# A change to a kernel

A Trainium2 kernel in Tile for eight cores. Each change is traced through the code before it is run; then its result is given, and at the end why.

## The inputs

From the reference program:

~~~python
D_MODEL = 1024
BATCH = 1
SEQ = 1024
DEPTH = 1
CHUNK = 64
HEAD_DIM = 64
A_Q_HEADS = 8
A_KV_HEADS = 2
A_GROUP = A_Q_HEADS // A_KV_HEADS
A_WINDOW = 128
A_BAND = A_WINDOW // CHUNK
B_HEADS = 8
B_LEFT_CHUNKS = 8
B_BAND = B_LEFT_CHUNKS + 1
B_REL_CLIP = 256
T5_BUCKETS = 32
T5_MAX_DIST = 128
D_FF = 4 * D_MODEL
EPS = 1e-6
SCALE = HEAD_DIM ** -0.5
NEG = -1e30
A_Q_W = A_Q_HEADS * HEAD_DIM
A_KV_W = A_KV_HEADS * HEAD_DIM
B_W = B_HEADS * HEAD_DIM
MIX_W = A_Q_W + B_W
IN_W = A_Q_W + 2 * A_KV_W + 3 * B_W
kernel_name = "hybrid_swa_sink_chunked_relbias_block"
_drawn_inputs = setup_float32
def setup_float32(seed: int = 0) -> dict:
    key = jax.random.key(0)
    ks = jax.random.split(key, 14)
    f32 = jnp.float32
    nrm = lambda k, shp, sc: jax.random.normal(k, shp, f32) * sc
    return {
        "x": nrm(ks[0], (BATCH, SEQ, D_MODEL), 1.0),
        "w_in": nrm(ks[1], (DEPTH, D_MODEL, IN_W), D_MODEL ** -0.5),
        "b_in": nrm(ks[2], (DEPTH, IN_W), 0.02),
        "w_out": nrm(ks[3], (DEPTH, MIX_W, D_MODEL), MIX_W ** -0.5),
        "sinks": nrm(ks[4], (DEPTH, A_Q_HEADS), 0.5),
        "t5_bias": nrm(ks[5], (T5_BUCKETS, A_Q_HEADS), 0.2),
        "rel_table": nrm(ks[6], (DEPTH, 2 * B_REL_CLIP + 1, B_HEADS), 0.2),
        "g_pre_mix": 1.0 + nrm(ks[7], (DEPTH, D_MODEL), 0.05),
        "g_post_mix": 1.0 + nrm(ks[8], (DEPTH, D_MODEL), 0.05),
        "g_pre_mlp": 1.0 + nrm(ks[9], (DEPTH, D_MODEL), 0.05),
        "g_post_mlp": 1.0 + nrm(ks[10], (DEPTH, D_MODEL), 0.05),
        "w_up": nrm(ks[11], (DEPTH, D_MODEL, D_FF), D_MODEL ** -0.5),
        "w_down": nrm(ks[12], (DEPTH, D_FF, D_MODEL), D_FF ** -0.5),
    }
def setup_float32(seed=0):
    import zlib
    import numpy as np
    out = dict(_drawn_inputs(seed))
    spreads = {}
    factors = {'sinks': 8.0}
    for name, (base, spread) in spreads.items():
        noise = np.random.default_rng([zlib.crc32(name.encode()), seed]).standard_normal(out[name].shape)
        drawn = base * np.exp(spread * noise) if base else spread * noise
        out[name] = __import__('jax').numpy.asarray(drawn.astype(out[name].dtype))
    for name, factor in factors.items():
        out[name] = (out[name] * factor).astype(out[name].dtype)
    return out
def setup_inputs():
    return {k: jnp.asarray(v).astype(jnp.bfloat16) for k, v in setup_float32(0).items()}
~~~

## The kernel

This version passes the check below.

~~~python
from contextlib import ExitStack
import numpy as np
import ml_dtypes
import concourse.bass as bass
from concourse import mybir
from concourse.libnrt import PhysicalAddress, get_fabric
F32 = mybir.dt.float32
BF = mybir.dt.bfloat16
ACT = mybir.ActivationFunctionType
ALU = mybir.AluOpType
AX = ("core_a", "core_b", "hbm")
P = 128
NT = 8
EPS = 1e-6
NEG = -1e30
SEQ = """
dm0:b0 dm1:b1 dm16:b2 dm12:b3 dm14:b0 sq0 dm25:b1 dm15:b2 dm23:b3 sq1 rs0 pw0 dm21:b0 dm22:b1
xs0:xs0 sq2 dm8:b2 rs1 pw1 nT0:b3 gT:b0 mem sq3 emm:b1 ev0 dm17:b2 dm10:b2 gcp xs1:xs1 dm18:b3
dm6:b0 ecp bvm:b2 bT:b3 nT1:b0 rs3 wq4 wq6 dm7:b1 wq0 extA wq7 dm11:b1 wq3 bvc pw3 dm20:b1 wq2
dm4:b2 wq1 rs2 dm3:b1 wq5 pw2 xs3:xs0 dm2:b2 tbm:b1 ev1 nT3:b2 xs2:xs1 Qm0:b0 tbc wk7 wk5 wk2 wk6
dm19:b1 wk1 wk4 sq4 nT2:b1 wk0 wk3 bcp ev3 Vm0:b3 Qe0 rs4 ev2 pw4 sq6 Km0:b2 Ve0 xs4:xs0 sq7 rs6
tam:b0 nT4:b1 pw6 tac Qm1:b3 Ke0 xs6:xs1 sq5 rs7 ev4 pw7 S0:S0 nT6:b0 M0:sc0 Qe1 Vm1:b2 rs5 ev6 pw5
E0:pp0 xs7:xs0 S1:S1 xs5:xs1 Km1:b1 Ve1 M1:sc1 PT0:b3 Ke1 nT5:b0 PE0:pT0 E1:pp1 S3:S0 ev5 PV0:b2
nT7:b1 M3:sc0 OA0:ob0 Km2:b3 OB0 ev7 E3:pp0 PT1:b0 OT0 S2:S1 PE1:pT1 g2T:b1 MX0 PV1:b0 Ke2 M2:sc1
PT3:b2 OA1:ob1 Qm2:b3 OB1 PE3:pT0 E2:pp1 g2c OT1 PV3:b2 MX1 Vm3:b1 OA3:ob0 Qe2 OB3 PT2:b0 Ve3 OT3
S5:S0 PE2:pT1 S4:S1 M5:sc0 PV2:b3 Qm3:b1 OA2:ob1 OB2 MX3 E5:pp0 M4:sc1 OT2 xoT:b0 Vm2:b2 MX2 xoc
E4:pp1 sendA xg PT5:b3 Km3:b0 Qe3 Ve2 PE5:pT0 PT4:b1 Ke3 dm9:b2 PE4:pT1 PV5:b3 S7:S0 OA5:ob0 OB5
so1A:b0 M7:sc0 S6:S1 qa1A OT5 E7:pp0 so0A:b2 M6:sc1 PV4:b1 gg1A qa0A MX5 E6:pp1 yg1A PT7:b3 gg0A
ss1A:b0 yg0A ts1A PE7:pT0 dm5:b2 OA4:ob1 pw1_A PT6:b0 OB4 dg1A OT4 PV7:b2 PE6:pT1 rb1A:b3 OA7:ob0
OB7 MX4 PV6:b0 rh1A OT7 dm24:b1 OA6:ob1 OB6 MX7 dm13:b1 rh2A OT6 MX6 upA0:u0 re1A sendB re2A sq2A
upA2:u1 rlA0 usA0 so1B:b2 rlA2 usA2 so0B:b1 qa1B gg1B yg1B ss2A:b0 qa0B xtA:b3 ts2A gg0B ss1B:b2 xeA
ev2A upA3:u0 yg0B ts1B pw1_B dg1B rb1B:b0 rlA3 upA1:u1 rh1B usA3 rh2B re1B upB3:u0 rlA1 re2B usA1
sq2B upB0:u1 rlB3 usB3 upB1:u0 rlB0 usB0 dnA0 rlB1 usB1 upB2:u1 dnA1 rlB2 usB2 dnA3 dnA4 dnA2
dnB0:b3:b1 dnA5 dnB3 dnB5 dnA6 dnB4 dnA7 dnB2 fq1A fq0A fe1A fe0A fsA:b2 ft1A:b0 fmA dnB1 f21A fpA
fo1A ft0A:b2 dnB6 f20A fo0A fzA xtB:b0 fq0B dnB7 xeB fe0B ft0B:b2 fq1B ss2B:b0 f20B fe1B fsB:b2 ts2B
ev2B ft1B:b0 fmB fpB f21B fo1B fo0B fz1B fz0B
""".split()
def input_shard_spec():
    return {
        "sinks": (None, AX),
        "t5_bias": (None, AX),
        "rel_table": (None, None, AX),
    }
def _t5_onehot():
    starts = [0, 1, 2, 3, 4, 5, 6, 7, 8, 12, 16, 23, 32, 46, 64, 91]
    m = np.zeros((32, 448), np.float32)
    for i in range(319):
        rel = i - 191
        n = abs(rel)
        b = max(j for j in range(16) if starts[j] <= n)
        m[b + (16 if rel > 0 else 0), i] = 1.0
    m[2, 320:448] = 1.0
    return m.astype(ml_dtypes.bfloat16)
def _dst(arm, rank):
    base = arm.logical - arm.logical % 8
    n0 = arm.pa.phys - arm.pa.phys % 8
    for k in range(n0, n0 + 8):
        pa = PhysicalAddress.from_phys(k, node_id=arm.pa.node_id)
        if pa.to_logical() == base + rank:
            mask = get_fabric().get_dma_mask(arm.pa.rid, int(arm.pa.se_id), pa.rid, int(pa.se_id))
            return dict(pid=pa.pnc, routing_id=pa.rid, dma_engine_mask=mask)
    raise AssertionError
def _fused(arm, sem, pairs):
    far_mask, far, near = 0, [], []
    for rank, src, dst in pairs:
        d = _dst(arm, rank)
        end = bass.Dst(dst, rid=d["routing_id"], pnc=d["pid"], write_sem=sem.sem)
        if d["dma_engine_mask"] == 0xFFFF:
            near.append(([src], [end]))
        else:
            far_mask = d["dma_engine_mask"]
            far.append(([src], [end]))
    return [bass.RemoteDMATransfer(dma_engine_mask=far_mask, pieces=far),
            bass.RemoteDMATransfer(dma_engine_mask=0xFFFF ^ far_mask, pieces=near)]
def kernel(tc, ins, outs):
    nc = tc.nc
    x, w_in, b_in, w_out = ins["x"], ins["w_in"], ins["b_in"], ins["w_out"]
    w_up, w_down = ins["w_up"], ins["w_down"]
    out = outs[0]
    PSUM = bass.MemoryType.PSUM
    with tc.manual_schedule(), ExitStack() as es:
        cst = es.enter_context(tc.tile_pool(name="cst", bufs=1))
        wts = es.enter_context(tc.tile_pool(name="wts", bufs=1))
        dram = es.enter_context(tc.tile_pool(name="dram", bufs=1, space=bass.MemoryType.DRAM))
        mix_recv = [cst.tile([P, 8, 64], BF, name=f"mix_recv{s}") for s in range(2)]
        c1 = ExitStack()
        cc = c1.enter_context(tc.collective(
            replica_groups=[list(range(8))], shared_outs=[m[:] for m in mix_recv], sems=2))
        x_sb = wts.tile([P, NT, 1024], BF, name="x_sb")
        w_out_sb = wts.tile([P, 8, 1024], BF, name="w_out_sb")
        w_up_sb = wts.tile([P, 8, 4096], BF, name="w_up_sb")
        w_dn_a = wts.tile([P, 16, 1024], BF, name="w_dn_a")
        st = es.enter_context(tc.tile_pool(name="st", bufs=1))
        ea = ExitStack()
        att = ea.enter_context(tc.tile_pool(name="att", bufs=1))
        wk = ea.enter_context(tc.tile_pool(name="wk", bufs=2))
        chain = []
        SYNC = mybir.DependencyInfo(mybir.DependencyClass.Sync, mybir.DependencyReason.DATA)
        def load(dst, src, window=4):
            d = nc.sync.dma_start(out=dst, in_=src)
            if len(chain) >= window:
                tc.add_manual_dep(d.ins, chain[-window].ins.name, SYNC, reason="load window")
            chain.append(d)
        t5c = cst.tile([32, 1], BF, name="t5c")
        oneh = cst.tile([32, 448], BF, name="oneh")
        idf_d = nc.inline_tensor(np.concatenate(
            [np.eye(P, dtype=np.float32), np.eye(P, dtype=np.float32)[::-1]], 1).astype(ml_dtypes.bfloat16), name="idf_c")
        oneh_d = nc.inline_tensor(_t5_onehot(), name="oneh_c")
        idf = cst.tile([P, 2 * P], BF, name="idf")
        ident, flip = idf[:, 0:P], idf[:, P:2 * P]
        xr = x[0, :, :].rearrange("(t p) d -> p t d", p=P)
        grow = cst.tile([8, P], BF, name="grow")
        grow2 = cst.tile([16, P], BF, name="grow2")
        rel = ins["rel_table"]
        padB = dram.tile([1, 512], BF, name="padB")
        r0 = rel[0, 0:1, :]
        TR = cst.tile([P, 576], BF, name="TR")
        mhalf = cst.tile([P, 2], F32, name="mhalf")
        nc.vector.memset(mhalf[:], -0.5)
        warm = cst.tile([P, 1], F32, name="warm")
        w_sb = att.tile([P, 8, 384], BF, name="w_sb")
        wir = w_in[0, :, :].rearrange("(k p) c -> p k c", p=P)
        wdst = w_sb[:, :, 128:384].rearrange("p k (a c) -> p k a c", a=2)
        bi = b_in[0, :]
        gb3 = cst.tile([3, P + 1], BF, name="gb3")
        nc.vector.memset(gb3[:], 0.0)
        x1T = [cst.tile([P, 4, 2, 64], BF, name=f"x1T{s}") for s in range(2)]
        zed = x1T[0][:].rearrange("p j h q -> p (j h q)")
        nc.vector.memset(zed, 0.0)
        load(x_sb[:, 0, :], xr[:, 0, :], 7)
        nc.scalar.dma_start(out=x_sb[:, 1, :], in_=xr[:, 1, :])
        load(idf[:], idf_d[:, :], 7)
        load(x_sb[:, 2, :], xr[:, 2, :], 7)
        nc.gpsimd.dma_start(out=x_sb[:, 3, :], in_=xr[:, 3, :])
        nc.gpsimd.dma_start(out=padB[:, 128:512], in_=rel[0, 0:384, :].rearrange("a b -> b a"))
        nc.gpsimd.dma_start(out=padB[0, 0:128].unsqueeze(1), in_=bass.AP(r0.tensor, r0.offset, [[0, 128], [1, 1]]))
        nc.gpsimd.dma_start(out=gb3[2:3, P:P + 1], in_=ins["sinks"][:, :])
        nc.scalar.activation(warm[:], mhalf[:, 0:1], ACT.Exp)
        nc.scalar.dma_start(out=t5c[:], in_=ins["t5_bias"][:, :])
        nc.scalar.dma_start(out=oneh[:], in_=oneh_d[:, :])
        nc.scalar.dma_start(out=grow[:], in_=ins["g_pre_mix"][0, :].rearrange("(k p) -> k p", p=P))
        pid = nc.sync.partition_id()
        c_q, c_k = pid * 64, (pid // 4) * 64
        for a in range(2):
            load(w_sb[:, :, a * 64:(a + 1) * 64], wir[:, :, bass.ds(c_q + a * 768, 64)], 7)
        load(gb3[0:1, 0:P].rearrange("o (a c) -> o a c", a=2),
             bi[0:1536].rearrange("(o a c) -> o a c", o=1, a=2)[:, :, bass.ds(c_q, 64)], 7)
        load(gb3[1:3, 0:64], bi[512:768].rearrange("(a c) -> a c", a=2)[:, bass.ds(c_k, 64)], 7)
        load(gb3[1:3, 64:128], bi[1280:2304].rearrange("(a c) -> a c", a=2)[:, bass.ds(c_q, 64)], 7)
        for a in range(2):
            load(wdst[:, :, a, 0:64], wir[:, :, bass.ds(c_k + 512 + a * 128, 64)], 7)
        pa_ = padB[:, :]
        load(TR[:, 0:384], bass.AP(pa_.tensor, pa_.offset + 1, [[1, P], [1, 384]]), 7)
        for a in range(2):
            load(wdst[:, :, a, 64:128], wir[:, :, bass.ds(c_q + 1280 + a * 512, 64)], 7)
        onesb = cst.tile([P, 1], BF, name="onesb")
        nc.vector.memset(onesb[:], 1.0)
        onesf = cst.tile([64, P], F32, name="onesf")
        nc.vector.memset(onesf[:], 1.0)
        xoT = cst.tile([P, 8, P], BF, name="xoT")
        hT = [cst.tile([P, 8, 64], BF, name=f"hT{s}") for s in range(2)]
        ps = es.enter_context(tc.tile_pool(name="ps", bufs=1, space=PSUM))
        esS = ExitStack()
        B = [ps.tile([P, 512], F32, name=f"B{i}") for i in range(4)]
        psS = esS.enter_context(tc.tile_pool(name="psS", bufs=1, space=PSUM))
        SB = [psS.tile([P, 1024], F32, name=f"SB{i}") for i in range(2)]
        xT = att.tile([P, 8, 1024], BF, name="xT")
        QA = att.tile([P, 1024], BF, name="QA")
        QB = att.tile([P, 1024], BF, name="QB")
        KT = att.tile([P, 1024], BF, name="KT")
        V = att.tile([P, NT, P], BF, name="V")
        mixT = [att.tile([P, 4 * P], BF, name=f"mixT{s}") for s in range(2)]
        scs = [att.tile([P, 897], F32, name=f"sc{i}") for i in range(2)]
        pps = [att.tile([P, 897], BF, name=f"pp{i}") for i in range(2)]
        xss = [att.tile([P, 1024], BF, name=f"xs{i}") for i in range(2)]
        pTs = [att.tile([P, 7, P], BF, name=f"pT{i}") for i in range(2)]
        obs = [att.tile([P, P], BF, name=f"ob{i}") for i in range(2)]
        e_sb = mixT[1][0:1, 0:320]
        x_own = x_sb[:, 0, :]
        ss = cst.tile([P, NT], F32, name="ss")
        rs0 = cst.tile([P, NT], F32, name="rs0")
        gv = cst.tile([P, 16], F32, name="gv")
        gv2 = cst.tile([P, 16], F32, name="gv2")
        g12 = cst.tile([P, 8], F32, name="g12")
        bq8 = cst.tile([P, 1], F32, name="bq8")
        bvb = cst.tile([P, P], BF, name="bvb")
        nsnk = cst.tile([P, 1], F32, name="nsnk")
        TB = cst.tile([P, 640], BF, name="TB")
        TA = cst.tile([P, 192], BF, name="TA")
        extA = dram.tile([1, 320], BF, name="extA")
        slot = {}
        def bank():
            return B[slot["b"][0]]
        def bank16():
            return bank()[:].bitcast(BF)
        def emm():
            keep["e"] = bank()
            nc.tensor.matmul(keep["e"][0:1, 0:320], t5c[:, :], oneh[:, 0:320], start=True, stop=True)
        def ecp():
            nc.vector.tensor_copy(e_sb, keep["e"][0:1, 0:320])
        def ext():
            nc.gpsimd.dma_start(out=extA[:, :], in_=e_sb)
            ea_ = extA[:, :]
            for t in range(4, NT):
                load(x_sb[:, t, :], xr[:, t, :], 6)
                if t == 5:
                    load(TR[:, 384:576], bass.AP(ea_.tensor, ea_.offset, [[1, P], [1, 192]]), 6)
            wo = w_out[0, :, :].rearrange("(b r p) d -> b p r d", b=2, p=64)
            wu = w_up[0, :, :].rearrange("(k p) f -> p k f", p=P)
            for b in range(2):
                for r in range(0, 8, 2):
                    load(w_out_sb[b * 64:(b + 1) * 64, r:r + 2, :], wo[b][:, r:r + 2, :])
            for i, g in enumerate(("g_post_mix", "g_pre_mlp")):
                load(grow2[i * 8:(i + 1) * 8, :], ins[g][0, :].rearrange("(k p) -> k p", p=P), 6)
            for a in range(2):
                load(x_own[a * 64:(a + 1) * 64, :], x[0, bass.ds(pid * 64 + a * 512, 64), :], 6)
            for g in range(4):
                for k in range(8):
                    load(w_up_sb[:, k, g * 1024:(g + 1) * 1024], wu[:, k, g * 1024:(g + 1) * 1024], 5)
            for k in range(16):
                load(w_dn_a[:, k, :], wd[:, k, :])
        wd = w_down[0, :, :].rearrange("(k p) d -> p k d", p=P)
        keep = {}
        def gT():
            keep["g"] = bank()[:, 0:4].bitcast(BF)
            nc.tensor.transpose(keep["g"], grow[:], idf[0:8, 0:8])
        def gcp():
            nc.vector.tensor_copy(gv[:, 0:8], keep["g"])
        def bT():
            keep["b3"] = bank()[:, 0:2].bitcast(BF)[:, 0:3]
            nc.tensor.transpose(keep["b3"], gb3[:, 0:P], idf[0:3, 0:3])
        def bcp():
            nc.vector.tensor_copy(gv[:, 8:11], keep["b3"])
            nc.vector.tensor_scalar(bq8[:], gv[:, 8:9], 0.125, None, ALU.mult)
        def g2T():
            keep["g2"] = bank()[:, 0:8].bitcast(BF)
            nc.tensor.transpose(keep["g2"], grow2[:], idf[0:16, 0:16])
        def g2c():
            nc.vector.tensor_copy(gv2[:], keep["g2"])
            nc.vector.tensor_tensor(g12[:], gv2[:, 0:8], gv2[:, 8:16], ALU.mult)
        def bvm():
            keep["bv"] = bank()
            nc.tensor.matmul(keep["bv"][:, 0:P + 1], oneh[0:3, 320:448], gb3[:], start=True, stop=True)
        def bvc():
            nc.vector.tensor_copy(bvb[:], keep["bv"][:, 0:P])
            nc.vector.tensor_scalar(nsnk[:], keep["bv"][:, P:P + 1], -1.0, None, ALU.mult)
        def tbm():
            keep["tb"] = bank()
            nc.tensor.matmul(keep["tb"][:, 0:384], flip, TR[:, 0:384], start=True, stop=True)
        def tbc():
            nc.vector.tensor_copy(TB[:, 256:640], keep["tb"][:, 0:384])
            nc.vector.tensor_copy(TB[:, 0:256], TB[:, 256:257].broadcast_to([P, 256]))
            nc.vector.memset(TB[0:64, 576:640], NEG)
            nc.vector.memset(TB[64:128, 0:64], NEG)
        def tam():
            keep["ta"] = bank()
            nc.tensor.matmul(keep["ta"][:, 0:192], flip, TR[:, 384:576], start=True, stop=True)
        def tac():
            nc.vector.tensor_copy(TA[:], keep["ta"][:, 0:192])
            nc.vector.memset(TA[0:64, 128:192], NEG)
            nc.vector.memset(TA[64:128, 0:64], NEG)
            for i in range(2):
                nc.vector.tensor_copy(scs[i][:, 896:897], nsnk[:])
        def mem():
            nc.gpsimd.memset(QA[64:128, :], 0.0)
            nc.gpsimd.memset(QB[0:64, :], 0.0)
            for i in range(2):
                nc.gpsimd.memset(pps[i][:, 640:704], 0.0)
        def wq(k):
            nc.vector.tensor_scalar(w_sb[:, k, 0:128], w_sb[:, k, 0:128], gv[:, k:k + 1], None, ALU.mult)
        def wk_(k):
            if k < 5:
                nc.vector.tensor_scalar(w_sb[:, k, 128:384], w_sb[:, k, 128:384], gv[:, k:k + 1], None, ALU.mult)
            else:
                nc.scalar.activation(w_sb[:, k, 128:384], w_sb[:, k, 128:384], ACT.Copy, scale=gv[:, k:k + 1])
        def sq(t):
            junk = wk.tile([P, 1024], BF, name="junk", bufs=1)
            nc.scalar.activation(junk[:], x_sb[:, t, :], ACT.Square, accum_out=ss[:, t:t + 1])
        def rs(t):
            nc.vector.tensor_scalar(rs0[:, t:t + 1], ss[:, t:t + 1], 1.0 / 1024, EPS, ALU.mult, ALU.add)
        def pw(t):
            nc.gpsimd.tensor_tensor(rs0[:, t:t + 1], rs0[:, t:t + 1], mhalf[:, 0:1], ALU.pow)
        def xs(t):
            keep["xs", t] = xss[slot["xs"][0]]
            nc.vector.tensor_scalar(keep["xs", t][:], x_sb[:, t, :], rs0[:, t:t + 1], None, ALU.mult)
        def nT(t):
            keep["nT", t] = bank16()
            for k in range(8):
                nc.tensor.transpose(keep["nT", t][:, k * P:(k + 1) * P], keep["xs", t][:, k * P:(k + 1) * P], ident)
        def ev(t):
            nc.vector.tensor_copy(xT[:, :, t * P:(t + 1) * P],
                                  keep["nT", t].rearrange("p (k q) -> p k q", k=8))
        def Qm(g):
            keep["Q", g] = bank()[:, 0:256]
            for k in range(8):
                nc.tensor.matmul(keep["Q", g], w_sb[:, k, 0:128], xT[:, k, g * 256:(g + 1) * 256],
                                 start=k == 0, stop=k == 7)
        def Qe(g):
            sl, pq = slice(g * 256, (g + 1) * 256), keep["Q", g]
            nc.scalar.activation(QA[0:64, sl], pq[0:64, :], ACT.Identity, bias=bq8[0:64, :], scale=0.125)
            nc.scalar.activation(QB[64:128, sl], pq[64:128, :], ACT.Identity, bias=bq8[64:128, :], scale=0.125)
        def Km(g):
            keep["K", g] = bank()[:, 0:256]
            for k in range(8):
                nc.tensor.matmul(keep["K", g], w_sb[:, k, 128:256], xT[:, k, g * 256:(g + 1) * 256],
                                 start=k == 0, stop=k == 7)
        def Ke(g):
            nc.scalar.activation(KT[:, g * 256:(g + 1) * 256], keep["K", g], ACT.Identity, bias=gv[:, 9:10])
        def Vm(g):
            keep["V", g] = bank()[:, 0:256]
            for i in range(2):
                t = 2 * g + i
                for k in range(8):
                    nc.tensor.matmul(keep["V", g][:, i * P:(i + 1) * P], xT[:, k, t * P:(t + 1) * P],
                                     w_sb[:, k, 256:384], start=k == 0, stop=k == 7)
        def Ve(g):
            nc.vector.tensor_tensor(V[:, 2 * g:2 * g + 2, :], keep["V", g].rearrange("p (i c) -> p i c", i=2),
                                    bvb[:].unsqueeze(1).broadcast_to([P, 2, P]), ALU.add)
        def S_(t):
            nk = min(t + 1, 5)
            o, k0 = (5 - nk) * P, (t - nk + 1) * P
            tok = slice(t * P, (t + 1) * P)
            S = keep["S", t] = SB[slot["S"][0]]
            if o < 512:
                nc.tensor.matmul(S[:, o:512], QB[:, tok], KT[:, k0:k0 + 512 - o], start=True, stop=True)
            nc.tensor.matmul(S[:, 512:640], QB[:, tok], KT[:, tok], start=True, stop=True)
            a0 = 704 if t > 0 else 768
            nc.tensor.matmul(S[:, a0:896], QA[:, tok], KT[:, t * P - (768 - a0):(t + 1) * P], start=True, stop=True)
            keep["o", t] = (nk, o, a0)
        def M_(t):
            nk, o, a0 = keep["o", t]
            S, sc = keep["S", t], scs[slot["sc"][0]]
            nm = wk.tile([P, 2], F32, name="nm", bufs=4)
            nc.vector.tensor_tensor_reduce(sc[:, o:640], S[:, o:640], TB[:, o:640], -1.0, 1e38,
                                           ALU.add, ALU.min, nm[:, 0:1])
            nc.vector.tensor_tensor_reduce(sc[:, a0:896], S[:, a0:896], TA[:, a0 - 704:192], -1.0, nsnk[:],
                                           ALU.add, ALU.min, nm[:, 1:2])
            keep["M", t] = (sc, nm)
        def E_(t):
            nk, o, a0 = keep["o", t]
            sc, nm = keep["M", t]
            pp = pps[slot["pp"][0]]
            r = wk.tile([P, 2], F32, name="rsum", bufs=4)
            nc.scalar.activation(pp[:, o:640], sc[:, o:640], ACT.Exp, bias=nm[:, 0:1], scale=-1.0, accum_out=r[:, 0:1])
            nc.scalar.activation(pp[:, a0:897], sc[:, a0:897], ACT.Exp, bias=nm[:, 1:2], scale=-1.0,
                                 accum_out=r[:, 1:2])
            keep["E", t] = (pp, r)
        def PT(t):
            nk, o, a0 = keep["o", t]
            pp = keep["E", t][0]
            tp = keep["PT", t] = bank16().rearrange("p (j q) -> p j q", j=8)
            for j in list(range(5 - nk, 5)) + ([5, 6] if t > 0 else [6]):
                nc.tensor.transpose(tp[:, j, :], pp[:, j * P:(j + 1) * P], ident)
        def PE_(t):
            nk = keep["o", t][0]
            tp, pT = keep["PT", t], pTs[slot["pT"][0]]
            if t > 0:
                nc.vector.tensor_copy(pT[:, 5 - nk:7, :], tp[:, 5 - nk:7, :])
            else:
                nc.vector.tensor_copy(pT[:, 4, :], tp[:, 4, :])
                nc.vector.tensor_copy(pT[:, 6, :], tp[:, 6, :])
            rr = wk.tile([P, 2], F32, name="rr", bufs=4)
            nc.vector.reciprocal(rr[:], keep["E", t][1][:])
            keep["pT", t] = (pT, rr)
        def PV(t):
            nk = keep["o", t][0]
            pT = keep["pT", t][0]
            po = keep["po", t] = bank()
            if t > 0:
                nc.tensor.matmul(po[:, 0:64], pT[:, 5, :], V[:, t - 1, 0:64], start=True, stop=False)
            nc.tensor.matmul(po[:, 0:64], pT[:, 6, :], V[:, t, 0:64], start=t == 0, stop=True)
            for j in range(5 - nk, 5):
                nc.tensor.matmul(po[:, 64:128], pT[:, j, :], V[:, t - 4 + j, 64:128], start=j == 5 - nk, stop=j == 4)
        def OA(t):
            if "ob" in slot:
                keep["ob", t] = obs[slot["ob"][0]]
            nc.scalar.activation(keep["ob", t][:, 0:64], keep["po", t][:, 0:64], ACT.Copy,
                                 scale=keep["pT", t][1][:, 1:2])
        def OB(t):
            nc.scalar.activation(keep["ob", t][:, 64:128], keep["po", t][:, 64:128], ACT.Copy,
                                 scale=keep["pT", t][1][:, 0:1])
        def OT(t):
            nc.tensor.transpose(keep["po", t][:, 128:192].bitcast(BF), keep["ob", t][:], ident)
        def MX(t):
            nc.vector.tensor_copy(mixT[t // 4][:, (t % 4) * P:(t % 4 + 1) * P],
                                  keep["po", t][:, 128:192].bitcast(BF))
        def send(s):
            for arm in tc.SwitchCoreId([mybir.EngineType.Pool], n=128):
                me = arm.logical % 8
                cc.remote_dma_fused(_fused(arm, cc.sems[s], [
                    (r, mixT[s][:, r * 64:(r + 1) * 64], mix_recv[s][:, me, :]) for r in range(8)]))
            cc.wait_inc(cc.sems[s], 64, acquire=[mix_recv[s][:]])
            if s == 1:
                c1.close()
        def xoT_():
            keep["xo"] = bank16()
            for k in range(8):
                nc.tensor.transpose(keep["xo"][:, k * P:(k + 1) * P], x_own[:, k * P:(k + 1) * P], ident)
        def xoc():
            nc.vector.tensor_copy(xoT[:], keep["xo"].rearrange("p (k q) -> p k q", k=8))
        def bcol(c):
            return c.unsqueeze(2).broadcast_to([P, c.shape[1], 64])
        ygs = [st.tile([P, 8, 64], F32, name=f"yg_{s}") for s in range(2)]
        ghs = [st.tile([P, 8, 64], F32, name=f"gh_{s}") for s in range(2)]
        sqs = [st.tile([P, 8, 64], BF, name=f"sq_{s}") for s in range(2)]
        rv = [st.tile([64, 1], F32, name=f"rv_{s}") for s in range(2)]
        dgs = [st.tile([64, 64], F32, name=f"dg_{s}") for s in range(2)]
        v2 = [st.tile([P, 2], F32, name=f"v2_{s}") for s in range(2)]
        xres = [st.tile([P, 512], BF, name=f"xr{i}") for i in range(2)]
        xgT = x_sb[:, 1, :].rearrange("p (k q) -> p k q", k=8)
        def xg():
            nc.vector.tensor_tensor(xgT, xoT[:], gv2[:, 8:16].unsqueeze(2).broadcast_to([P, 8, P]), ALU.mult)
        def so(s, h):
            y = keep["y", s, h] = bank()[:, 0:256].rearrange("p (m q) -> p m q", m=4)
            for m in range(4):
                c = (4 * h + m) * P
                for r in range(8):
                    nc.tensor.matmul(y[:, m, :], w_out_sb[:, r, c:c + P], mix_recv[s][:, r, :],
                                     start=r == 0, stop=r == 7)
        def qa(s, h):
            nc.scalar.activation(sqs[s][:, 4 * h:4 * h + 4, :], keep["y", s, h], ACT.Square)
        def gg(s, h):
            nc.vector.tensor_tensor(ghs[s][:, 4 * h:4 * h + 4, :], keep["y", s, h], bcol(g12[:, 4 * h:4 * h + 4]), ALU.mult)
        def yg(s, h):
            nc.vector.tensor_tensor(ygs[s][:, 4 * h:4 * h + 4, :], keep["y", s, h], bcol(gv2[:, 4 * h:4 * h + 4]), ALU.mult)
        def ss1(s):
            z = keep["z", s] = bank()
            for m in range(8):
                nc.tensor.matmul(z[0:64, 0:1], sqs[s][:, m, :], onesb[:], start=m == 0, stop=m == 7)
        def ts1(s):
            nc.vector.tensor_scalar(rv[s][:], keep["z", s][0:64, 0:1], 1.0 / 1024, EPS, ALU.mult, ALU.add)
        def pw1(s):
            nc.gpsimd.tensor_tensor(rv[s][:], rv[s][:], mhalf[0:64, 0:1], ALU.pow)
        def dg1(s):
            nc.vector.tensor_scalar(dgs[s][:], idf[0:64, 0:64], rv[s][:], None, ALU.mult)
        def rb1(s):
            keep["R", s] = bank()
            nc.tensor.matmul(keep["R", s][:, 0:64], onesf[:], dgs[s][:], start=True, stop=True)
        def R(s):
            return keep["R", s][:, 0:64].unsqueeze(1).broadcast_to([P, 8, 64])
        def rh1(s):
            nc.vector.tensor_tensor(ghs[s][:], ghs[s][:], R(s), ALU.mult)
        def rh2(s):
            nc.vector.tensor_tensor(hT[s][:], ghs[s][:], xgT[:, :, s * 64:(s + 1) * 64], ALU.add)
        def re1(s):
            nc.vector.tensor_tensor(ygs[s][:], ygs[s][:], R(s), ALU.mult)
        def re2(s):
            nc.vector.tensor_tensor(x1T[s][:].rearrange("p j h q -> p h j q"),
                                    ygs[s][:].rearrange("p (h j) q -> p h j q", h=2),
                                    xoT[:, :, s * 64:(s + 1) * 64].rearrange("p (h j) q -> p h j q", h=2), ALU.add)
        def sq2(s):
            nc.scalar.activation(sqs[s][:].rearrange("p m q -> p (m q)"), x1T[s][:].rearrange("p j h q -> p (j h q)"),
                                 ACT.Square)
        def ssum(z, sq):
            for h in range(2):
                for m in range(8):
                    nc.tensor.matmul(z[h * 64:(h + 1) * 64, 0:1], sq[:, m, :], onesb[:], start=m == 0, stop=m == 7)
        def ss2(s):
            keep["z2", s] = bank()
            ssum(keep["z2", s], sqs[s])
        def ts2(s):
            nc.vector.tensor_scalar(v2[s][:, 0:1], keep["z2", s][:, 0:1], 1.0 / 1024, EPS, ALU.mult, ALU.add)
        def ev2(s):
            nc.vector.scalar_tensor_tensor(v2[s][:, 1:2], v2[s][:, 0:1], EPS, v2[s][:, 0:1], ALU.mult, ALU.mult)
        late = {}
        def open_late():
            ea.close()
            esS.close()
            psL = es.enter_context(tc.tile_pool(name="psL", bufs=1, space=PSUM))
            late["u"] = [psL.tile([P, 512], F32, name=f"u{i}") for i in range(2)]
            late["ya"] = [psL.tile([P, 512], F32, name=f"ya{i}") for i in range(2)]
            mp = es.enter_context(tc.tile_pool(name="mp", bufs=1))
            late["mp"] = mp
            late["w_dn_b"] = mp.tile([P, 16, 1024], BF, name="w_dn_b")
            for k in range(16, 32):
                load(late["w_dn_b"][:, k - 16, :], wd[:, k, :])
            late["gb"] = mp.tile([P, 512], BF, name="gb")
            for a in range(2):
                nc.sync.dma_start(out=late["gb"][a * 64:(a + 1) * 64, :],
                                  in_=ins["g_post_mlp"][0, a * 512:(a + 1) * 512].partition_broadcast(64))
            late["ye"] = [mp.tile([P, 4, 2, 64], BF, name=f"ye{i}") for i in range(2)]
            late["sq"] = [mp.tile([P, 8, 64], BF, name=f"fsq{i}") for i in range(2)]
            late["t2"] = [w_out_sb[:, i, :].bitcast(F32) for i in range(2)]
            late["ob"] = [mp.tile([P, 512], BF, name="obA"), [mp.tile([P, 256], BF, name=f"obB{b}") for b in range(2)]]
            late["r3"] = [mp.tile([P, 1], F32, name=f"r3_{i}") for i in range(2)]
            late["uT"] = mp.tile([P, 32, P], BF, name="uT")
            late["ur"] = [mp.tile([P, 8, 64], F32, name=f"ur{i}") for i in range(2)]
        def up(s, g):
            if not late:
                open_late()
            u = keep["u", s, g] = late["u"][slot["u"][0]][:].rearrange("p (f q) -> p f q", f=8)
            keep["ur", s, g] = late["ur"][slot["u"][0]]
            for f in range(8):
                for k in range(8):
                    c = (g * 8 + f) * P
                    nc.tensor.matmul(u[:, f, :], w_up_sb[:, k, c:c + P], hT[s][:, k, :], start=k == 0, stop=k == 7)
        def rl(s, g):
            nc.scalar.activation(keep["ur", s, g][:], keep["u", s, g], ACT.Relu)
        def us(s, g):
            ur = keep["ur", s, g]
            nc.vector.tensor_tensor(late["uT"][:, g * 8:(g + 1) * 8, s * 64:(s + 1) * 64], ur[:], ur[:], ALU.mult)
        def dn(s, c):
            if c == 0:
                d = [i[:] for i in late["ya"]] if s == 0 else [B[i][:] for i in slot["b"]]
                keep["d", s] = [i[:, 0:256].rearrange("p (h j q) -> p h j q", h=2, j=2) for i in d]
            if s == 0 or c < 6:
                ks, js = range(4 * c, 4 * c + 4), range(4)
            else:
                ks, js = range(24, 32), range(2 * (c - 6), 2 * (c - 5))
            for k in ks:
                w = w_dn_a[:, k, :] if k < 16 else late["w_dn_b"][:, k - 16, :]
                for h in range(2):
                    for j in js:
                        m = 4 * h + j
                        nc.tensor.matmul(keep["d", s][j // 2][:, h, j % 2, :], w[:, m * P:(m + 1) * P],
                                         late["uT"][:, k, s * 64:(s + 1) * 64],
                                         start=k == 0 and m in (0, 2), stop=k == 31, skip_group_check=True)
        def xt(s):
            keep["xt", s] = bank()[:].bitcast(BF)[:, 0:512]
            for j in range(4):
                nc.tensor.transpose(keep["xt", s][:, j * P:(j + 1) * P], x1T[s][:, j, :, :].rearrange("p h q -> p (h q)"), ident)
        def xe(s):
            nc.scalar.copy(xres[s][:], keep["xt", s])
        def fq(s, b):
            nc.scalar.activation(late["sq"][s][:, 4 * b:4 * b + 4, :].rearrange("p (h j) q -> p h j q", h=2),
                                 keep["d", s][b], ACT.Square)
        def fe(s, b):
            nc.vector.tensor_copy(late["ye"][s][:, 2 * b:2 * b + 2, :, :].rearrange("p j h q -> p h j q"), keep["d", s][b])
        def ft(s, b):
            t = keep["ft", s, b] = bank()[:].bitcast(BF)[:, 0:256]
            for j in range(2):
                nc.tensor.transpose(t[:, j * P:(j + 1) * P],
                                    late["ye"][s][:, 2 * b + j, :, :].rearrange("p h q -> p (h q)"), ident)
        def fs(s):
            keep["fs", s] = bank()
            ssum(keep["fs", s], late["sq"][s])
        def f2(s, b):
            c = slice(b * 256, (b + 1) * 256)
            nc.vector.tensor_tensor(late["t2"][s][:, c], keep["ft", s, b], late["gb"][:, c], ALU.mult)
        def fm(s):
            nc.vector.tensor_scalar(late["r3"][s][:], keep["fs", s][:, 0:1], 1.0 / 1024, v2[s][:, 1:2], ALU.mult, ALU.add)
        def fp(s):
            nc.gpsimd.tensor_tensor(late["r3"][s][:], late["r3"][s][:], mhalf[:, 0:1], ALU.pow)
        def fo(s, b):
            c = slice(b * 256, (b + 1) * 256)
            nc.vector.scalar_tensor_tensor(late["ob"][0][:, c] if s == 0 else late["ob"][1][b][:], late["t2"][s][:, c], late["r3"][s][:], xres[s][:, c],
                                           ALU.mult, ALU.add)
        gather = [x_sb[:, :, 0:512], x_sb[:, :, 512:768], x_sb[:, :, 768:1024]]
        def fz(i):
            if "cc" not in late:
                late["cc"] = es.enter_context(tc.collective(
                    replica_groups=[list(range(8))], shared_outs=[x_sb[:]], sems=3))
            c = late["cc"]
            src = late["ob"][0] if i == 0 else late["ob"][1][i - 1]
            for arm in tc.SwitchCoreId([mybir.EngineType.Pool], n=128):
                c.remote_dma(gather[i][:, arm.logical % 8, :], src[:], remote_sem=c.sems[i], **_dst(arm, 0))
        def stores(i, engines):
            c = late["cc"]
            for arm in tc.SwitchCoreId([mybir.EngineType.Pool], n=128):
                if arm.logical % 8 == 0:
                    c.wait_inc(c.sems[i], 96, acquire=[gather[i]])
            outr = out[0, min(i, 1) * 512:(min(i, 1) + 1) * 512, :].rearrange("(r q) (h c) -> h q r c", q=64, h=2)
            if i > 0:
                outr = outr[:, :, :, (i - 1) * 256:i * 256]
            for h in range(2):
                engines[h].dma_start(out=outr[h], in_=gather[i][h * 64:(h + 1) * 64, :, :])
        def fzA():
            fz(0)
            stores(0, (nc.sync, nc.sync))
        def dm(_):
            nc.tensor.matmul(bank()[:], zed[:, 0:P], zed, start=True, stop=True)
        one = dict(emm=emm, ecp=ecp, extA=ext, gT=gT, gcp=gcp, g2T=g2T, g2c=g2c, bvm=bvm, bvc=bvc, tbm=tbm, tbc=tbc,
                   tam=tam, tac=tac, mem=mem, xoT=xoT_, xoc=xoc, xg=xg, bT=bT, bcp=bcp, fzA=fzA, fz0B=lambda: fz(1), fz1B=lambda: fz(2), sendA=lambda: send(0), sendB=lambda: send(1))
        num = dict(sq=sq, rs=rs, pw=pw, xs=xs, nT=nT, ev=ev, wq=wq, wk=wk_, Qm=Qm, Qe=Qe, Km=Km, Ke=Ke, Vm=Vm, Ve=Ve,
                   S=S_, M=M_, E=E_, PT=PT, PE=PE_, PV=PV, OA=OA, OB=OB, OT=OT, MX=MX)
        strm = dict(ss1=ss1, ts1=ts1, pw1_=pw1, dg1=dg1, rb1=rb1, rh1=rh1, rh2=rh2, re1=re1, re2=re2, sq2=sq2,
                    ss2=ss2, ts2=ts2, ev2=ev2, xt=xt, xe=xe, fs=fs, fm=fm, fp=fp)
        half = dict(so=so, qa=qa, gg=gg, yg=yg, fq=fq, fe=fe, ft=ft, f2=f2, fo=fo)
        mlp = dict(up=up, rl=rl, us=us, dn=dn)
        for item in SEQ:
            name, *slots = item.split(":")
            slot.clear()
            for a in slots:
                slot.setdefault(a[:-1], []).append(int(a[-1]))
            if name.startswith("dm"):
                dm(name)
            elif name in one:
                one[name]()
            elif name[:-1] in num:
                num[name[:-1]](int(name[-1]))
            elif name[:-2] in half and name[-2] in "01":
                half[name[:-2]]("AB".index(name[-1]), int(name[-2]))
            elif name[:-1] in strm:
                strm[name[:-1]]("AB".index(name[-1]))
            else:
                mlp[name[:-2]]("AB".index(name[-2]), int(name[-1]))
        stores(1, (nc.sync, nc.scalar))
        stores(2, (nc.sync, nc.scalar))
~~~

## The check

Each version is built for the chip and then run in the instruction-level simulator with its race detector on. The run must end, and the outputs must be finite and agree with the reference within bounds. A version can fail by a data race, a semaphore race, a deadlock, NaN or inf, wrong values, a read of memory that it has not written, or a refusal by the build. The simulator fills memory that was never written with NaN and refuses most reads of bytes that still belong to an earlier tile. Tile gives a tile its slot at its first write; tiles of one tag take their slots in the order in which the code first writes them, while other ready work may be reordered; a deadlock over slots is found when the kernel is built. The race detector takes semaphore waits and drains, with what follows from them, as order. Queue order serves between TensorE's matmuls and transposes, except in the row-tile case below; on another engine it does not order a compute instruction's write after an earlier compute instruction's read, whatever the distance. It also counts as data races, when nothing orders them, two engines on one PSUM bank and 32-partition quadrant, reads included; two matmuls from different row tiles of one tiling mode into one bank and quadrant; and two Pool instructions in which different Q7 cores both read or both write the same 16 partitions, the cores being counted from each operand's start partition. A wait on an engine's compute instruction covers its earlier compute instructions. Most reads of SBUF or PSUM bytes last written under another tensor's name are refused, padding included.

## Change 1, to the kernel above

~~~diff
--- before.py
+++ after.py
@@ -134,6 +134,8 @@
         nc.gpsimd.dma_start(out=x_sb[:, 3, :], in_=xr[:, 3, :])
         nc.gpsimd.dma_start(out=padB[:, 128:512], in_=rel[0, 0:384, :].rearrange("a b -> b a"))
         nc.gpsimd.dma_start(out=padB[0, 0:128].unsqueeze(1), in_=bass.AP(r0.tensor, r0.offset, [[0, 128], [1, 1]]))
+        for i, g in enumerate(("g_post_mix", "g_pre_mlp")):
+            nc.gpsimd.dma_start(out=grow2[i * 8:(i + 1) * 8, :], in_=ins[g][0, :].rearrange("(k p) -> k p", p=P))
         nc.gpsimd.dma_start(out=gb3[2:3, P:P + 1], in_=ins["sinks"][:, :])
         nc.scalar.activation(warm[:], mhalf[:, 0:1], ACT.Exp)
         nc.scalar.dma_start(out=t5c[:], in_=ins["t5_bias"][:, :])
@@ -203,17 +205,14 @@
             ea_ = extA[:, :]
             for t in range(4, NT):
                 load(x_sb[:, t, :], xr[:, t, :], 6)
-                if t == 5:
-                    load(TR[:, 384:576], bass.AP(ea_.tensor, ea_.offset, [[1, P], [1, 192]]), 6)
+            load(TR[:, 384:576], bass.AP(ea_.tensor, ea_.offset, [[1, P], [1, 192]]), 6)
+            for a in range(2):
+                load(x_own[a * 64:(a + 1) * 64, :], x[0, bass.ds(pid * 64 + a * 512, 64), :], 6)
             wo = w_out[0, :, :].rearrange("(b r p) d -> b p r d", b=2, p=64)
             wu = w_up[0, :, :].rearrange("(k p) f -> p k f", p=P)
             for b in range(2):
                 for r in range(0, 8, 2):
                     load(w_out_sb[b * 64:(b + 1) * 64, r:r + 2, :], wo[b][:, r:r + 2, :])
-            for i, g in enumerate(("g_post_mix", "g_pre_mlp")):
-                load(grow2[i * 8:(i + 1) * 8, :], ins[g][0, :].rearrange("(k p) -> k p", p=P), 6)
-            for a in range(2):
-                load(x_own[a * 64:(a + 1) * 64, :], x[0, bass.ds(pid * 64 + a * 512, 64), :], 6)
             for g in range(4):
                 for k in range(8):
                     load(w_up_sb[:, k, g * 1024:(g + 1) * 1024], wu[:, k, g * 1024:(g + 1) * 1024], 5)
@@ -546,31 +545,38 @@
             nc.vector.scalar_tensor_tensor(late["ob"][0][:, c] if s == 0 else late["ob"][1][b][:], late["t2"][s][:, c], late["r3"][s][:], xres[s][:, c],
                                            ALU.mult, ALU.add)
         gather = [x_sb[:, :, 0:512], x_sb[:, :, 512:768], x_sb[:, :, 768:1024]]
-        def fz(i):
+        def fz(ids):
             if "cc" not in late:
                 late["cc"] = es.enter_context(tc.collective(
                     replica_groups=[list(range(8))], shared_outs=[x_sb[:]], sems=3))
             c = late["cc"]
+            for arm in tc.SwitchCoreId([mybir.EngineType.Pool], n=128):
+                me = arm.logical % 8
+                for i in ids:
+                    src = late["ob"][0] if i == 0 else late["ob"][1][i - 1]
+                    c.remote_dma(gather[i][:, me, :], src[:], remote_sem=c.sems[i], **_dst(arm, 0 if me else 1))
+        def view(i):
+            v = out[0, min(i, 1) * 512:(min(i, 1) + 1) * 512, :].rearrange("(r q) (h c) -> h q r c", q=64, h=2)
+            return v if i == 0 else v[:, :, :, (i - 1) * 256:i * 256]
+        def own(i, eng):
             src = late["ob"][0] if i == 0 else late["ob"][1][i - 1]
-            for arm in tc.SwitchCoreId([mybir.EngineType.Pool], n=128):
-                c.remote_dma(gather[i][:, arm.logical % 8, :], src[:], remote_sem=c.sems[i], **_dst(arm, 0))
+            for h in range(2):
+                eng.dma_start(out=view(i)[h, :, 0, :], in_=src[h * 64:(h + 1) * 64, :])
         def stores(i, engines):
             c = late["cc"]
             for arm in tc.SwitchCoreId([mybir.EngineType.Pool], n=128):
-                if arm.logical % 8 == 0:
-                    c.wait_inc(c.sems[i], 96, acquire=[gather[i]])
-            outr = out[0, min(i, 1) * 512:(min(i, 1) + 1) * 512, :].rearrange("(r q) (h c) -> h q r c", q=64, h=2)
-            if i > 0:
-                outr = outr[:, :, :, (i - 1) * 256:i * 256]
+                if arm.logical % 8 < 2:
+                    c.wait_inc(c.sems[i], (80, 16)[arm.logical % 8], acquire=[gather[i]])
             for h in range(2):
-                engines[h].dma_start(out=outr[h], in_=gather[i][h * 64:(h + 1) * 64, :, :])
+                engines[h].dma_start(out=view(i)[h, :, 1:8, :], in_=gather[i][h * 64:(h + 1) * 64, 1:8, :])
         def fzA():
-            fz(0)
+            fz([0])
+            own(0, nc.sync)
             stores(0, (nc.sync, nc.sync))
         def dm(_):
             nc.tensor.matmul(bank()[:], zed[:, 0:P], zed, start=True, stop=True)
         one = dict(emm=emm, ecp=ecp, extA=ext, gT=gT, gcp=gcp, g2T=g2T, g2c=g2c, bvm=bvm, bvc=bvc, tbm=tbm, tbc=tbc,
-                   tam=tam, tac=tac, mem=mem, xoT=xoT_, xoc=xoc, xg=xg, bT=bT, bcp=bcp, fzA=fzA, fz0B=lambda: fz(1), fz1B=lambda: fz(2), sendA=lambda: send(0), sendB=lambda: send(1))
+                   tam=tam, tac=tac, mem=mem, xoT=xoT_, xoc=xoc, xg=xg, bT=bT, bcp=bcp, fzA=fzA, fz0B=lambda: None, fz1B=lambda: fz([1, 2]), sendA=lambda: send(0), sendB=lambda: send(1))
         num = dict(sq=sq, rs=rs, pw=pw, xs=xs, nT=nT, ev=ev, wq=wq, wk=wk_, Qm=Qm, Qe=Qe, Km=Km, Ke=Ke, Vm=Vm, Ve=Ve,
                    S=S_, M=M_, E=E_, PT=PT, PE=PE_, PV=PV, OA=OA, OB=OB, OT=OT, MX=MX)
         strm = dict(ss1=ss1, ts1=ts1, pw1_=pw1, dg1=dg1, rb1=rb1, rh1=rh1, rh2=rh2, re1=re1, re2=re2, sq2=sq2,
@@ -594,5 +600,7 @@
                 strm[name[:-1]]("AB".index(name[-1]))
             else:
                 mlp[name[:-2]]("AB".index(name[-2]), int(name[-1]))
+        own(1, nc.scalar)
+        own(2, nc.scalar)
         stores(1, (nc.sync, nc.scalar))
         stores(2, (nc.sync, nc.scalar))
~~~

### Trace

1. Hunks in order.
 - Preamble: two `nc.gpsimd.dma_start` calls fill `grow2[0:8]` and `grow2[8:16]`.
 - `ext`: the `TR[:, 384:576]` load moves after the loop over t, the `x_own` loads move ahead of the `w_out_sb` loads, and the two old `grow2` loads go.
 - `fz(ids)`: one arm may send several pieces. Ranks 1 to 7 send to rank 0, and rank 0 sends to rank 1. This touches `gather[i]` and `c.sems[i]`.
 - `view` and `own`: a core's own block is stored straight from `late["ob"]`.
 - `stores`: waits become 80 (rank 0) and 16 (rank 1), and only blocks 1:8 are read.
 - `fzA` calls `own(0, nc.sync)`; `fz0B` becomes empty; `fz1B` sends pieces 1 and 2.
 - Tail: `own(1)` and `own(2)` on the scalar queue.

2. `grow2`. It is created before the preamble as `cst.tile([16, P], BF)`, so the name exists. The source `ins[g][0, :].rearrange("(k p) -> k p", p=P)` is [8, 128] bf16, and each destination is [8, 128] bf16, so there is no cast and no shape mismatch. A DMA destination may start at partition 8. The first reader is `g2T`, traced much later, and both halves are written under the same name before it. The removed loads carried only window waits, and the read-after-write edge for `g2T` now comes from the Pool DMAs. The Pool neighbours are other DMAs into `padB` and `gb3`, which are disjoint bytes.

3. Order inside `ext`. Does `load(x_own...)` overwrite `x_sb[:, 0, :]` before its old readers are done? The readers of token tile 0 are `sq0` and `xs0`. In `SEQ`, `sq0` stands on the first line and `xs0:xs0` on the second, while `extA` comes after `wq7`. Both are traced before the load, so the write-after-read edges are recorded and Tile emits the waits. The later reader, `xoT_`, follows the load.

4. Can the sync queue now block itself? The new order is x_sb 4, 5, 6, 7, `TR`, `x_own` twice, then eight `w_out_sb` loads. `TR` waits for the Pool DMA into `extA`, which waits for `ecp`; that needs `emm`, fed by `t5c` and `oneh` on the scalar queue. `x_own` waits for `sq0` and `xs0`, which need tile 0 (already loaded), `rs0` and `pw0`. None of these needs a later sync load. The window edge always names `chain[-window]`, an earlier entry: the first `w_out_sb` load names the entry four back, x_sb 7. Every edge points backwards.

5. `TR[:, 384:576]` is read by `tam`, after `extA` in `SEQ`. `TR[:, 0:384]` was loaded earlier and is disjoint. The late move only delays `tam`.

6. Is 80 the right count? Let n ranks be near rank 0, itself included, with f engines in the far mask. The passing gather wait gives 16n + f(8-n) = 96. The passing mix exchange, where near transfers use `0xFFFF ^ far_mask`, gives n(16-f) + f(8-n) = 64. Subtracting gives nf = 32; then 2n + f = 16, so n = 4 and f = 8. Dropping rank 0's own send, whose mask is the full one, leaves 3·16 + 4·8 = 80. The constant matches `(80, 16)[0]`.

7. Is 16 right at rank 1? Rank 0 sends there with `_dst(arm, 1)`. The wait holds if rank 1 is one of the four near ranks. The Trainium skill's debugging page says that cores 2k and 2k+1 share an SEngine; the mapping from logical to physical numbers inside `to_logical` is not printed. With adjacent ranks on adjacent cores the mask is full and 16 arrive. If the pair were far, 8 would arrive and rank 1 would hang. The printed lines do not show `get_dma_mask`, so a small risk stays.

8. Waiting cycles between cores. In `fzA`, rank 0 issues its send on Pool and then waits for 80; rank 1 sends and then waits for 16; ranks 2 to 7 send without waiting. Each send precedes its core's wait. For pieces 1 and 2, both sends come in one arm before either wait. No send depends on another core's wait for the same piece.

9. The merged send. The tail of `SEQ` is `fo1B fo0B fz1B fz0B`. At `fz1B` both `late["ob"][1][1]` and `late["ob"][1][0]` are written, so ids 1 and 2 each have a source. Shapes: [128, 256] into `x_sb[:, me, 512:768]` and `x_sb[:, me, 768:1024]`. `late["cc"]` was opened by `fzA`. The three semaphores stay separate, so no increment of one piece can meet another's wait.

10. Does rank 0's write race on rank 1? It lands in block 0 of `gather[i]`, and rank 1's stores read `[:, 1:8, :]`. The bytes are disjoint, and rank 1 waits for the arrival besides. Earlier reads of `x_sb` on rank 1 (`rh2` through `xgT`, `xoT_`) precede the opening of the collective, which lists `x_sb` in `shared_outs` for every rank. Rank 1 enters it as rank 0 did.

11. Reads on ranks without a wait. Ranks 2 to 7 store blocks 1:8 of `x_sb`; rank 1 does likewise after its wait. Those bytes were written by the loads of tiles 1 to 7, under the name `x_sb`, so none is unwritten. Those outputs already held such stale values before the change, which points to rank 0's output as the one compared.

12. Rank 0's output. `view(0)` is [h 2, q 64, r 8, c 512]. `own(0)` writes `view(0)[h, :, 0, :]`, [64, 512], from `src[h * 64:(h + 1) * 64, :]`, [64, 512]: rows 0 to 63. `stores` writes r = 1 to 7, rows 64 to 511. For i = 1 and 2 the base row is 512 and c is 0:256 or 256:512 of each half, from [64, 256] sources. Every row and column is written once. The partition order h·64 + q matches that of `xt` and `ft`, whose transposes join h and q.

13. The new DMAs against their sources: `own(0)` follows `fo0A` and `fo1A`; `own(1)` and `own(2)` follow `fo0B` and `fo1B`. No later line rewrites those `ob` tiles, and the remote sends only read them. `own(0)` on sync stands before the stores that wait for the gather, so it is not held by them. The scalar queue has no compute after `own(1)`.

14. Weighing. No certain fault was found. The riskiest new access is rank 0's write into rank 1 with its wait of 16: the race side is closed by the `1:8` slice in `stores`, and the count by adjacent cores being near. The other constant, 80, follows from 96 and 64. The forecast is that the version passes, with a hang on rank 1's count as the main alternative.

Verdict before the run: it passes the check (chance of passing: 85 in 100).

### Result

The version passed the check.

## Why change 1 passed

A near version failed with a semaphore race:

~~~text
concourse.bass_interp.WorkerRaceCondition: Worker process crashed during simulation: 2 (exit code 1)
Worker 2 raised bass_rust.SemaphoreRace: core 0 (I-2390) increments semaphore 103:collective_2_88 from 0 to 16 but is not ordered after Pool (I-6138), which cleared it: on hardware the increment may land before that and be discarded.
~~~

From that version to this one:

~~~diff
--- before.py
+++ after.py
@@ -566,6 +566,6 @@
             c = late["cc"]
             for arm in tc.SwitchCoreId([mybir.EngineType.Pool], n=128):
-                if arm.logical % 8 == 0:
-                    c.wait_inc(c.sems[i], 80, acquire=[gather[i]])
+                if arm.logical % 8 < 2:
+                    c.wait_inc(c.sems[i], (80, 16)[arm.logical % 8], acquire=[gather[i]])
             for h in range(2):
                 engines[h].dma_start(out=view(i)[h, :, 1:8, :], in_=gather[i][h * 64:(h + 1) * 64, 1:8, :])
~~~

The riskiest spot is rank 1, which receives gather data only because rank 0's own send now goes to `_dst(arm, 0 if me else 1)`. Each of the three pieces raises rank 1's `c.sems[i]` by 16.

The near version announced a count only under `if arm.logical % 8 == 0:`, so nothing at rank 1 waited for that arrival. Its run reported core 0 raising semaphore 103 "from 0 to 16" without order after the Pool clear I-6138. The semaphore is rank 1's, since the differing lines change only rank 1's announcement, rank 0's gather sends go only to rank 1, and 16 is what one full send adds.

This version's `if arm.logical % 8 < 2:` with `(80, 16)[arm.logical % 8]` announces the 16. The deciding rule is the tool's: `wait_inc` as called here declares a count and itself holds no engine, later accesses to the `acquire=` buffers wait for it, and the announced count is waited for by kernel end. The arrival is therefore waited for on rank 1, which orders it; the detector reports a remote increment that nothing orders, whether it lands early or late.

In the kernel before the change every core sent its gather pieces to rank 0, whose arm announced all 96, so no other core received an unannounced count. Rank 0's 80 is the same 96 less its own 16.

On a chip. No chip run of this version is shown, and a pass in the simulator leaves that open.

The trace in hindsight. Steps 6 and 7 decided it by matching 80 and 16 to the sends, but 16 was weighed only as a possible hang; that an unannounced arrival which nothing orders is a semaphore race was not named.

Step 3, "`extA` comes after `wq7`": `SEQ` has `wq0 extA wq7`; `sq0` and `xs0` still precede it.

Step 8, "then waits for 80": `wait_inc` as called here holds no engine.

Step 11, "Reads on ranks without a wait": after the join the stores wait for the largest count, 80, the join padding the other arms. "written by the loads of tiles 1 to 7": `xg` later rewrote block 1 through `xgT`.

The pass, with "from 0 to 16", settles step 7's doubt about an unprinted mask in the simulator: 16 arrive, not 8.

To carry over. When a change sends remote data to a core that received none in that collective before, check that this core's arm announces the count arriving on each semaphore, even if its data is never used.
